# A change to a kernel

A Trainium2 kernel in raw Bass. Each change is traced through the code before it is run; then its result is given, and at the end why.

## The inputs

From the reference program:

~~~python
D_MODEL = 1024
BATCH = 1
SEQ = 256
DEPTH = 2
CHUNK = 64
EPS = 1e-6
CONV_CH = D_MODEL // 2
CONV_WIDTH = 31
GLA_HEADS = 4
GLA_DK = D_MODEL // 16
GLA_DV = D_MODEL // 8
GLA_GATE_RANK = 16
GLA_GATE_TAU = 16.0
FOX_HEADS = 16
FOX_HD = D_MODEL // FOX_HEADS
Q_BLOCK = 128
PEER_HEADS = 8
PEER_NKEYS = 128
PEER_N = PEER_NKEYS * PEER_NKEYS
PEER_QDIM = 256
PEER_TOPK = 16
PEER_TOKEN_BLOCK = 128
EVEN_IN = 2 * CONV_CH + 2 * GLA_HEADS * GLA_DK + 2 * GLA_HEADS * GLA_DV + GLA_GATE_RANK
ODD_IN = 3 * FOX_HEADS * FOX_HD + FOX_HEADS
DEPTH_2 = 1
HEAD_DIM = 64
NSA_HEADS = 8
NSA_KV_HEADS = 2
NSA_GROUP = NSA_HEADS // NSA_KV_HEADS
SB_HEADS = 8
CMP_BLOCK = 32
CMP_STRIDE = 16
CMP_HIDDEN = HEAD_DIM
SEL_BLOCK = 64
SEL_TOPK = 16
WINDOW = 512
NSA_QBLOCK = 64
SB_QBLOCK = 128
N_BUCKETS = 32
MAX_DISTANCE = 128
D_FF = 4 * D_MODEL
FORCED_BONUS = 1e4
NEG_BLOCK = -1e9
NEG_LOGIT = -1e30
Q_A_W = NSA_HEADS * HEAD_DIM
KV_A_W = NSA_KV_HEADS * HEAD_DIM
GATE_A_W = NSA_HEADS * 3
def setup_inputs(seed=0):
    out = dict(first_inputs(seed))
    for name, value in second_inputs(seed + 1).items():
        if name != "x":
            out[name + "_2"] = value
    return out
def setup_inputs(seed=0):
    import zlib
    import numpy as np
    out = dict(_drawn_inputs(seed))
    spreads = {}
    factors = {'ev_conv_ln_b': 5.232,
     'ev_gate_b': 3.277,
     'od_q_norm_g': 4.989,
     'od_k_norm_g': 5.228,
     'ffn_norm': 4.26,
     'rel_bias_2': 4.926,
     'norm1_g_2': 8.0,
     'norm2_g_2': 7.97,
     'cmp_pos_2': 3.343,
     'cmp_k_w1_2': 5.302,
     'cmp_k_w2_2': 5.366,
     'q_norm_g_2': 8.0,
     'k_norm_g_2': 8.0}
    for name, (base, spread) in spreads.items():
        noise = np.random.default_rng([zlib.crc32(name.encode()), seed]).standard_normal(out[name].shape)
        drawn = base * np.exp(spread * noise) if base else spread * noise
        out[name] = jnp.asarray(drawn.astype(out[name].dtype))
    for name, factor in factors.items():
        out[name] = (out[name] * factor).astype(out[name].dtype)
    return out
~~~

## The kernel

This version passes the check below. Parts that the changes do not touch are left out, as marked.

~~~python
from contextlib import ExitStack
import numpy as np
import concourse.bass as bass
import concourse.mybir as mybir
F32 = mybir.dt.float32
F32R = mybir.dt.float32r
U32 = mybir.dt.uint32
ALU = mybir.AluOpType
ACT = mybir.ActivationFunctionType
AX = mybir.AxisListType.X
T = 256
D = 1024
# ... lines 13 to 38 left out
NCST = _n
# ... lines 40 to 46 left out
NCOL = _n
# ... lines 48 to 50 left out
        lo, hi = CST[name]
# ... lines 52 to 98 left out
class Marks:
# ... lines 100 to 111 left out
    def of(self, name):
        return self.sem[TOLD_ON.get(name, name)]
class Done:
    def __init__(self, eng, ins, step):
        self.eng, self.ins, self.step = eng, ins, step
    def then_inc(self, name, *key):
        said = self.eng.marks.count(self.eng.name, name, key, self.step)
        if self.ins is not None:
            self.ins.then_inc(self.eng.marks.of(name), self.step)
        return said
class Engine:
    def __init__(self, name, marks, e):
        self.name, self.marks, self.e, self.seen, self.table = name, marks, e, {}, None
    def wait_ge(self, name, *key):
        if self.e is None:
            return
        sem, v = self.marks.of(name), self.marks.value[(name, *key)]
        if self.seen.get(sem.name, 0) < v:
            self.seen[sem.name] = v
            self.e.wait_ge(sem, v)
    def did(self, ins):
        return Done(self, ins, 1)
    def matmul(self, out, lhsT, rhs, start, stop, skip=False):
        return self.did(self.e and self.e.matmul(out, lhsT, rhs, start=start, stop=stop, skip_group_check=skip))
    def transpose(self, out, in_, identity):
        return self.did(self.e and self.e.transpose(out, in_, identity))
    def activation(self, out, in_, func, **kw):
        need = TABLE.get(func)
        if need and need != self.table:
            self.table = need
            if need == LNEXP and self.e:
                self.e.preload_act_table_set(need)
        return self.did(self.e and self.e.activation(out, in_, func, **kw))
# ... lines 145 to 149 left out
    def tensor_tensor(self, out, a, b, op):
        return self.did(self.e and self.e.tensor_tensor(out, a, b, op))
# ... lines 152 to 155 left out
    def scalar_tensor_tensor(self, out, a, s, b, op0, op1):
        return self.did(self.e and self.e.scalar_tensor_tensor(out=out, in0=a, scalar=s, in1=b, op0=op0, op1=op1))
    def tensor_copy(self, out, a):
        return self.did(self.e and self.e.tensor_copy(out, a))
# ... lines 160 to 175 left out
    def dma_start(self, out, in_):
        return Done(self, self.e and self.e.dma_start(out, in_), 16)
LNEXP = "natural_log_exp_and_others"
TABLE = {ACT.Exp: LNEXP, ACT.Ln: LNEXP, ACT.Gelu: "gelu", ACT.Silu: "silu_and_others", ACT.Sigmoid: "sigmoid"}
MUL, ADD, SUB, MAX, MIN, EQ = ALU.mult, ALU.add, ALU.subtract, ALU.max, ALU.min, ALU.is_equal
COPY = ACT.Copy
class Piece:
    def __init__(self, g, name, at, width, slot, before):
        self.g, self.name, self.at, self.width, self.slot, self.before = g, name, at, width, slot, before
# ... lines 185 to 190 left out
def flat(pieces):
    at, out = 0, []
    for w in pieces:
        out.append((at, w))
        at += 128 * w
# ... lines 196 to 198 left out
WEIGHTS = {
# ... lines 200 to 205 left out
def declare(nc, arrays):
    io = {}
    for name, a in arrays.items():
        io[name] = nc.dram_tensor(f"in_{name}", a.shape, F32, kind="ExternalInput").ap()
    io["out"] = nc.dram_tensor("out_0", (128, 8 * T), F32, kind="ExternalOutput").ap()
    io["fd_t"] = nc.dram_tensor("fd", (8 * 384,), F32, kind="Internal")
    io["fd"] = io["fd_t"].ap()
    io["xs"] = nc.dram_tensor("xs", (128, 2048), F32, kind="Internal").ap()
    return io
def program(nc, io):
    with ExitStack() as ctx:
        build(nc, io, ctx)
def build(nc, io, ctx):
    marks = Marks(nc, ctx)
    sb = lambda name, n: ctx.enter_context(nc.sbuf_tensor(name, [128, n], F32))
    chunks = lambda a, c: a.rearrange("p (c t) -> p c t", c=c)
    AR, XR, A = 22016, 6144, 3 * WSLOT
# ... lines 223 to 229 left out
    xTf, cst, col, small = sb("xT", 2048), sb("cst", NCST), sb("col", NCOL), sb("small", 1024)
    gtmp = sb("gtmp", 512).rearrange("p (n t) -> p n t", n=2)
    PS = ctx.enter_context(nc.psum_tensor("PS", [128, 8, 512], F32))
    def in_f32r(name, lo, n):
        return nc.alloc_sbuf_tensor_at(f"r_{name}", [128, n], F32R, offset=mem_at + 4 * (A + lo))
    hhi = in_f32r("hhi", AR, 2048)
    hlo = nc.alloc_sbuf_tensor_at("r_hlo", [128, 2048], F32R, offset=hT_at)
# ... lines 237 to 242 stand in the diff
    xT, hT = chunks(xTf[:, :], 8), chunks(hTf[:, :], 8)
    def C(name, rows=128):
        lo, hi = CST[name]
        return cst[0:rows, lo:hi]
    def P(name, i=None):
        lo, hi = COL[name]
# ... lines 249 to 253 left out
    cs, mod = small[:, 528:536], small[:, 536:584]
    pieces, parts, uses = [], [], {}
    ring = {"n": 0, "holds": [None] * NW}
    def piece(name, p):
        at, w = flat(WEIGHTS[name])[p]
        slot = ring["n"] % NW
        ring["n"] += 1
        pieces.append(Piece(len(pieces), name, at, w, slot, ring["holds"][slot]))
# ... lines 262 to 277 left out
    def cut_R(name, p):
        x = uses[name, p]
        w = chunks(wring[x.slot][:, 0:x.width], 8)
# ... lines 281 to 283 left out
    def sh(n):
        p = parts[n]
        return SH[n % 2][:, 0:p.a * p.b].rearrange("p (a b) -> p a b", a=p.a)
    def sl(n):
        p = parts[n]
        return SL[n % 2][:, 0:p.a * p.b].rearrange("p (a b) -> p a b", a=p.a)
    def load(sp, x):
        if x.before:
            sp.wait_ge(*done(x.before))
        src = io[x.name][x.at:x.at + 128 * x.width].rearrange("(p f) -> p f", p=128)
        sp.dma_start(wring[x.slot][:, 0:x.width], src).then_inc(f"w{x.slot}", x.g)
    def hi(ac, n):
# ... lines 296 to 298 left out
        ac.activation(sh(n), parts[n].raw, COPY).then_inc("hi", n)
    def lo(ve, n):
        ve.wait_ge("hi", n)
        ve.tensor_tensor(sl(n), parts[n].raw, sh(n).bitcast(F32), SUB).then_inc("lo", n)
    emptied = [None] * 8
    def mm_T(pe, n, out, s, start=True, stop=True, after_norm=None, after=None, k0=0):
        h, l = sh(n), sl(n)
        a = parts[n].a
        pe.wait_ge("hi", n)
        for k in range(a):
            if after_norm is not None:
                pe.wait_ge("hhi", after_norm, k)
            elif after:
                pe.wait_ge(after[0], k0 + k)
            pe.matmul(out, h[:, k, :], s[0][:, k0 + k, :], start and k == 0, False)
            if after_norm is not None:
                pe.wait_ge("hloP" if k % 4 == 3 else "hlo", after_norm, k)
            elif after:
                pe.wait_ge(after[1], k0 + k)
            pe.matmul(out, h[:, k, :], s[1][:, k0 + k, :], False, False)
# ... lines 319 to 324 stand in the diff
            pe.wait_ge(*emptied[b])
        mm_T(pe, n, PS[0:parts[n].b, b, 0:256], (hhiv, hlov), after_norm=after_norm)
        emptied[b] = evicted
    def block_R(pe, ns, banks, evicted):
        for _ in parts_R(pe, ns, banks, evicted):
            pass
    def parts_R(pe, ns, banks, evicted):
        for u, n in enumerate(ns):
            h, l = sh(n), sl(n)
# ... lines 334 to 344 left out
            last.then_inc("wdone", n)
# ... lines 346 to 351 left out
    def square(ac, k, c, into=None):
        ac.wait_ge(*x_ready(k, c))
        ac.activation((hT if into is None else into)[:, c, :], xT[:, c, :], ACT.Square).then_inc("sq", k, c)
    def square_sum(pe, k, c, of=None):
        if c == 0 and emptied[0]:
            pe.wait_ge(*emptied[0])
        pe.wait_ge("sqP" if k == 0 and c >= 4 else "sq", k, c)
        last = pe.matmul(PS[:, 0, 0:256], ones, (hT if of is None else of)[:, c, :], c == 0, c == 7)
# ... lines 360 to 362 left out
    def norm_ac(ac, k, shift=None):
# ... lines 364 to 366 left out
        ac.activation(rr_, rr_, ACT.Exp, scale=-0.5).then_inc("rr", k)
        for c in range(8):
            ac.wait_ge("hP" if c % 4 == 3 else "h", k, c)
            if shift is None or c % 4 == 3:
                ac.activation(hhiv[:, c, :], hT[:, c, :], COPY).then_inc("hhi", k, c)
            else:
                ac.activation(hhiv[:, c, :], hT[:, c, :], ACT.Identity, bias=shift(c)).then_inc("hhi", k, c)
    def norm_ve(ve, k, n, gain, shift=None):
        lo(ve, n)
        ve.wait_ge("rr", k)
        def low(c):
            ve.wait_ge("hhi", k, c)
            if shift is None:
                ve.tensor_tensor(hlov[:, c, :], hT[:, c, :], hhiv[:, c, :].bitcast(F32), SUB).then_inc("hlo", k, c)
            else:
                ve.scalar_tensor_tensor(hlov[:, c, :], hT[:, c, :], shift(c), hhiv[:, c, :].bitcast(F32), ADD, SUB).then_inc("hlo", k, c)
        own = (0, 1, 2, 4, 5, 6)
        for i, c in enumerate(own):
            ve.scalar_tensor_tensor(hT[:, c, :], xT[:, c, :], gain(c), rr_, MUL, MUL).then_inc("h", k, c)
# ... lines 386 to 388 left out
    def norm_po(po, k, gain, shift=None):
        po.wait_ge("rr", k)
        for c in (3, 7):
            h = hT[:, c, :]
            po.wait_ge(*po.tensor_tensor(h, xT[:, c, :], rr_, MUL).then_inc("scaledP"))
            if shift is None:
                po.tensor_scalar(h, h, gain(c), MUL).then_inc("hP", k, c)
            else:
                po.tensor_scalar(h, h, gain(c), MUL, shift(c), ADD).then_inc("hP", k, c)
        for c in (3, 7):
            po.wait_ge("hhi", k, c)
            po.tensor_tensor(hlov[:, c, :], hT[:, c, :], hhiv[:, c, :].bitcast(F32), SUB).then_inc("hloP", k, c)
    rrT, restart = small[:, 600:602], small[:, 640:896]
    def gained_hi(ac, k, c, dst, gain):
        ac.wait_ge(*x_ready(k, c))
        ac.activation(dst[:, c, :], xT[:, c, :], ACT.Identity, scale=gain(c)).then_inc("ghi", k, c)
    def gained_lo(ve, k, c, dst, hi_, gain):
        ve.wait_ge("ghi", k, c)
        ve.scalar_tensor_tensor(dst[:, c, :], xT[:, c, :], gain(c), hi_[:, c, :].bitcast(F32), MUL, SUB).then_inc("glo", k, c)
    def gained_block(pe, n, b, s, k, evicted, sums, squares=None):
# ... lines 409 to 426 left out
        pe.matmul(out, h[:, 7, :], s[1][:, 7, :], False, True).then_inc("wdone", n)
# ... lines 428 to 432 left out
        ac.activation(rr_, rr_, ACT.Exp, scale=-0.5).then_inc("rr", k)
# ... lines 434 to 440 left out
    def turned_scale(ac, k, b):
        ac.wait_ge("rrTp", k)
        ac.activation(rrT, PS[:, b, 0:2], COPY).then_inc("rrT", k)
    def head_norm_ac(ac, src, w, sq, r, banks, key, after):
        for i in after:
            ac.wait_ge(*i)
        ac.activation(sq[:, 0:w], src, ACT.Square).then_inc("hn_sq", key)
# ... lines 448 to 453 left out
    def head_norm_pe(pe, w, sq, banks, key):
        for i in range(0, w, 512):
# ... lines 456 to 459 left out
            pe.matmul(PS[:, b, 0:m], C("bd64"), sq[:, i:i + m], True, True).then_inc("hn_ss", key, i)
# ... lines 461 to 486 left out
    gatef, rTf, yf, qkf, of, o2 = (take(1024) for _ in range(6))
    gate, rT, y, qk = (chunks(a, 4) for a in (gatef, rTf, yf, qkf))
# ... lines 489 to 522 left out
    def even_po(po):
# ... lines 524 to 526 left out
        for c in range(4, 8):
            po.wait_ge(f"x{c // 2}", 0)
            po.tensor_tensor(first_squares[:, c, :], xT[:, c, :], xT[:, c, :], MUL).then_inc("sqP", 0, c)
# ... lines 530 to 534 left out
        for c in range(4):
            po.wait_ge("sig", c)
            po.tensor_tensor(gate[:, c, :], gate[:, c, :], rr_, MUL).then_inc("gate_s", c)
        for i, (c, w) in enumerate(TAPPED):
# ... lines 539 to 543 left out
            po.tensor_tensor(y[:, c, :], y[:, c, :] if w > 1 else tapped[(i - 1) % 8], tapped[i % 8], ADD).then_inc("convP", c, w)
    def even_ac(ac):
        ac.dma_start(col[:, :], io["cols"]).then_inc("col", 0)
        ac.dma_start(cst[:, 0:256], io["cst"][:, 0:256]).then_inc("one", 0)
# ... lines 548 to 558 left out
        def evict(n):
            ac.wait_ge("wdone", n)
# ... lines 561 to 570 left out
        for c in range(2):
            ac.wait_ge("gate", c)
# ... lines 573 to 576 left out
        ac.activation(w1, w1, ACT.Ln, bias=onet).then_inc("softplus", 0)
# ... lines 578 to 648 left out
        ac.activation(o2, o2, ACT.Exp, scale=-0.5).then_inc("orr", 0)
# ... lines 650 to 665 left out
        ac.activation(mean, mean, ACT.Exp, scale=-0.5).then_inc("rstd", 0)
# ... lines 667 to 693 left out
    def even_ve(ve):
# ... lines 695 to 754 left out
        ve.wait_ge(*ve.scalar_tensor_tensor(bf, bf, 0.0, w1, MIN, SUB).then_inc("dveC"))
# ... lines 756 to 840 left out
        ve.wait_ge(*ve.scalar_tensor_tensor(of, of, P("glag", 0), o2, MUL, MUL).then_inc("dveC"))
        ve.wait_ge("silu_r", 0)
        ve.tensor_tensor(yTf[:, 1024:2048], of, rTf, MUL).then_inc("yb", 0)
# ... lines 844 to 881 left out
    def residual_out(ve, c):
        ve.wait_ge("wdone", EV_OUT[8 + c])
        ve.tensor_tensor(xT[:, c, :], PS[:, c, 0:256], xT[:, c, :], ADD).then_inc("x", 0, c)
    def even_pe(pe):
# ... lines 886 to 919 left out
        for n in range(1, 9):
# ... lines 921 to 923 left out
            if n == 1:
                pe.wait_ge("gw2", 0)
                pe.wait_ge("scaled_e", 0)
                for c in range(2):
                    bank_wait(pe, 6 + c)
                    pe.matmul(PS[:, 6 + c, 0:256], gw2[:, 128 * c:128 * c + 128], glr[0:16, :], True, True).then_inc("gate", c)
# ... lines 930 to 1017 left out
    qTb = [chunks(take(1024), 4) for _ in range(2)]
# ... lines 1019 to 1048 left out
    x_squares = chunks(arena[:, 10240:12288], 8)
    def peer(layer):
# ... lines 1051 to 1061 left out
        def table(name, j):
            i = raw_tile(io[f"{name}{layer}"][131072 * j:131072 * j + 131072].rearrange("(p f) -> p f", p=128))
            n = part(raw[i % 4].rearrange("p (c e) -> p c e", c=8), (f"raw{i % 4}", layer, i))
            tiles[i].append(("lo", n))
# ... lines 1066 to 1068 left out
        for j in range(128):
            if j < 127:
                V.append(table("v", j + 1))
            if layer == 0 and 4 <= j < 124 and (j - 4) % 2 == 0 and (j - 4) % 10 < 8:
                pc, q = (j - 4) // 10, (j - 4) % 10 // 2
                at, w = flat(WEIGHTS["ada"])[pc]
                i = raw_tile(io["ada"][at:at + 128 * w].rearrange("(p f) -> p f", p=128)[:, 1024 * q:1024 * q + 1024])
# ... lines 1076 to 1083 left out
        def peer_sp(sp):
            for p in range(4):
                load(sp, uses[f"wq{layer}", p])
            if layer:
                sp.wait_ge("x", k - 1, 7)
# ... lines 1089 to 1099 stand in the diff
                    sp.dma_start(xTf[:, :], io["xs"]).then_inc("x_in", layer)
# ... lines 1101 to 1107 stand in the diff
            for g in range(64):
                s = 4 * (g % 2)
                po.wait_ge("eT", layer, g // 32)
                if g >= 2:
                    po.wait_ge("prod", layer, g - 2)
# ... lines 1113 to 1116 left out
        def peer_ac(ac):
            qs = [n for p in WQ for n in p]
            for i, n in enumerate(qs):
                p, j = i // 4, i % 4
                if i + 1 < len(qs):
                    hi(ac, n + 1)
# ... lines 1123 to 1135 stand in the diff
                    score_copies(ac, p - 1)
            hi(ac, U[0])
            score_copies(ac, 3)
            for j in range(128):
# ... lines 1140 to 1143 left out
                if j in (C_FROM - 1, C_FROM):
# ... lines 1145 to 1147 left out
                    for i in range(3):
                        ac.activation(eT[i][:, w], PS[:, 4 + t, 128 * i:128 * i + 128], COPY)
                    for i in range(2):
                        d = ac.activation(eT[3 + i][:, w], PS[:, 4 + t, 128 * i:128 * i + 128], COPY, scale=-1.0)
                    d.then_inc("eT", layer, t)
                    if t == 0:
                        ac.wait_ge("x_out", layer)
                        hots_ac(ac, 0)
                        hots_ac(ac, 1)
                for g in GROUPS[j - 1] if j else []:
                    ac.wait_ge("prod", layer, g)
                    ac.activation(av[:, j:128, 4 * g:4 * g + 4], PS[:, 4 + g % 4, :].rearrange("p (t j) -> p j t", t=4)[:, j:128, :],
                                  COPY).then_inc("placed", layer, g)
# ... lines 1161 to 1164 left out
                ac.wait_ge("wdone", U[j])
# ... lines 1166 to 1185 left out
            for i in (0, 2):
                ac.wait_ge("mixed", layer, i)
                ac.activation(mixed[:, i, :], PS[:, 4 + i, :], COPY).then_inc("rows_a", layer, i)
# ... lines 1189 to 1207 left out
        def coef_high(ac, j):
            if j >= 3:
                ac.wait_ge("wdone", V[j - 3])
# ... lines 1211 to 1216 left out
            ac.activation(CH[j % 3][:, :], av[:, j, :], COPY).then_inc("c_hi", layer, j)
# ... lines 1218 to 1231 left out
        def choices(ve):
            g, s = GT.rearrange("p (h k) -> p h k", h=16), SC.rearrange("p (h k) -> p h k", h=16)
            for t in range(2):
# ... lines 1235 to 1239 left out
                ve.wait_ge(*ve.tensor_copy(f16, i16).then_inc("dveC"))
                ve.wait_ge(*ve.tensor_scalar(f16[:, :, 0:16], f16[:, :, 0:16], 128.0, MUL).then_inc("dveC"))
                yield 6
                for dst, src in ((cand, v16), (ecand, f16)):
                    off = 0
                    for i0, i1, n in ((0, 1, 16), (1, 2, 8), (2, 3, 5), (3, 4, 4), (4, 5, 3), (5, 8, 2), (8, 16, 1)):
# ... lines 1246 to 1249 left out
                        d = ve.tensor_tensor(dv, x, z, ADD)
# ... lines 1251 to 1264 left out
                d = ve.tensor_copy(p16f, p16).then_inc("dveC")
# ... lines 1266 to 1268 left out
                for h in range(8):
# ... lines 1270 to 1278 left out
                    d = ve.tensor_reduce(EF[:, 128 * t + 16 * h:128 * t + 16 * h + 16], hv, ADD).then_inc("dveC")
                    yield 10
            ve.wait_ge(*d)
            ve.wait_ge(*ve.tensor_copy(EI, EF).then_inc("dveC"))
            ve.tensor_scalar(E2.bitcast(U32), EI, 127, ALU.bitwise_and)
            ve.wait_ge(*ve.tensor_scalar(E1.bitcast(U32), EI, 7, ALU.logical_shift_right).then_inc("dveC"))
# ... lines 1285 to 1288 left out
            ve.wait_ge(*ve.tensor_reduce(st[:, 0:16], g, ADD).then_inc("dveC"))
            ve.wait_ge(*ve.reciprocal(st[:, 16:32], st[:, 0:16]).then_inc("dveC"))
            ve.tensor_tensor(g, g, st[:, 16:32].rearrange("p (h o) -> p h o", o=1).broadcast_to([128, 16, 16]), MUL).then_inc("gates", layer)
            yield 10
        COST = 2 * (16 * 15 + 6 + 28 + 8 * 13 + 8 * 30) + 25
# ... lines 1294 to 1307 stand in the diff
                if g >= 2:
                    ve.wait_ge("prod", layer, g - 2)
                ve.wait_ge("eT", layer, g // 32)
                n = 4 * g + 3
                if g % 4 != 1:
# ... lines 1313 to 1321 left out
            for j in range(128):
                if j == C_FROM:
                    ve.wait_ge("x_out", layer)
# ... lines 1325 to 1355 left out
            for c in range(8):
                ve.wait_ge("turned", layer, c)
                ve.tensor_tensor(xT[:, c, :], PS[:, c, 0:256], xT[:, c, :], ADD).then_inc("x", k, c)
# ... lines 1359 to 1362 left out
        def modulation_ve(ve, j):
# ... lines 1364 to 1367 left out
            if q < 4:
# ... lines 1369 to 1376 left out
                else:
                    ve.wait_ge("ada", pc, q - 1)
                    d = ve.scalar_tensor_tensor(ada_sum, r_[:, 0:512], cs[:, 2 * q:2 * q + 1], ada_sum, MUL, ADD)
                ve.wait_ge(*d.then_inc("dveC"))
                ve.scalar_tensor_tensor(ada_sum, r_[:, 512:1024], cs[:, 2 * q + 1:2 * q + 2], ada_sum, MUL, ADD).then_inc("ada", pc, q)
            else:
                ve.wait_ge("ada_sum", pc)
                ve.tensor_tensor(mod[:, 4 * pc:4 * pc + 4], PS[:, pc % 4, 0:4], P("adab")[:, 4 * pc:4 * pc + 4], ADD).then_inc("mod", pc)
        def modulation_pe(pe, j):
# ... lines 1386 to 1394 left out
            emptied[b] = ("mod", pc)
        def peer_pe(pe):
            def score(p):
                pe.wait_ge("q", layer, p, 3)
                pe.wait_ge("keys", layer)
                for t in range(2):
                    b = 4 + 2 * (p % 2) + t
                    bank_wait(pe, b)
                    for j in range(4):
                        last = pe.matmul(PS[:, b, 128 * j:128 * j + 128], qTb[p % 2][:, j, 128 * t:128 * t + 128],
                                         keys[:, 4 * p + j, :], True, True)
                    last.then_inc("scored", layer, p, t)
                    emptied[b] = ("scores", layer, p, t)
            for i, n in enumerate(n for p in WQ for n in p):
                if i == 0:
# ... lines 1410 to 1416 stand in the diff
                if i % 4 == 3 and i >= 7:
                    score(i // 4 - 1)
            score(3)
            for j in range(128):
# ... lines 1421 to 1443 left out
            for j in range(128):
                h, l = (a(V[j]).rearrange("p c e -> p (c e)") for a in (sh, sl))
# ... lines 1446 to 1451 left out
                if j < 127:
# ... lines 1453 to 1460 left out
                    m.then_inc("wdone", V[j])
# ... lines 1462 to 1501 left out
    def soft_ac_b(ac, st, i, PT):
# ... lines 1503 to 1505 left out
        ac.activation(PT[i % 2], PS[:, 2 + i % 2, 0:384], COPY).then_inc("pt", st, i)
    def soft_ve_a(ve, st, i, L, sm, bias):
# ... lines 1508 to 1511 left out
        ve.wait_ge(*ve.tensor_tensor(l, PS[:, i % 2, 0:384], bias, ADD).then_inc("biased", st, i))
        ve.tensor_reduce(s[:, 0:1], l[:, 0:256], MAX, negate=True)
        ve.tensor_reduce(s[:, 1:2], l[:, 256:384], MAX, negate=True).then_inc("rowmax", st, i)
    def soft_ve_b(ve, st, i, L, sm, mult=None):
# ... lines 1516 to 1524 left out
    def odd():
# ... lines 1526 to 1549 left out
        sqk, rk, sq, r = (take(1024) for _ in range(4))
# ... lines 1551 to 1578 left out
        def out_ac(ac, dst, n, b):
            ac.wait_ge("wdone", n)
            ac.activation(dst, PS[:, b, 0:256], COPY).then_inc("out", n)
        def v_ac(ac, n, banks, p):
            ac.wait_ge("wdone", n)
            for t in range(2):
                ac.activation(v[:, t, 512 * p:512 * p + 512], PS[:, banks[t], :], ACT.Identity, scale=rrT[:, t:t + 1]).then_inc("out", n, t)
        def square_ac(ac, src, sq, last, key):
# ... lines 1587 to 1589 left out
            ac.activation(sq, src, ACT.Square).then_inc("hn_sq", key)
# ... lines 1591 to 1612 left out
        def odd_ac(ac):
# ... lines 1614 to 1639 left out
            def split_high(c):
                ac.wait_ge("oT", c)
                ac.wait_ge("wdone", NV2[3])
                ac.activation(hhiv[:, c, :], oT[:, c, :], COPY).then_inc("ohi", c)
            for s in range(9):
# ... lines 1645 to 1654 left out
                if s:
                    c = s - 1
                    ac.wait_ge("pv", "od", 2 * c + 1)
                    ac.activation(oT[:, c, :], PS[:, 4 + c % 2, 0:256], COPY).then_inc("oT", c)
# ... lines 1659 to 1687 left out
        def half_add(ve, n):
            ve.wait_ge("wdone", OUT[0][n])
            ve.tensor_tensor(xT[:, n, :], PS[:, 6 + n % 2, 0:256], xT[:, n, :], ADD).then_inc("xh", n)
        def odd_ve(ve):
            ve.wait_ge("x", 1, 7)
            ve.tensor_scalar(qg, P("qg", 0), 0.125, MUL).then_inc("qg", 0)
            ve.tensor_tensor(two[:, :], ident[:, 0:16], ident[:, 32:48], ADD).then_inc("two", 0)
            def scaled(i):
                n = MAIN[i]
                ve.wait_ge("wdone", n)
# ... lines 1698 to 1702 left out
            for i, n in enumerate(MAIN + MORE[0:2]):
# ... lines 1704 to 1707 left out
                if i == 7:
                    ve.wait_ge("softplus", 1)
                    ve.wait_ge(*ve.scalar_tensor_tensor(f2[0:16, :], z16, 0.0, f1[0:16, :], MIN, SUB).then_inc("dveC"))
                    ve.wait_ge(*ve.tensor_scalar(f2[0:16, :], f2[0:16, :], -1.0, MUL).then_inc("dveC"))
                    ve.wait_ge(*ve.tensor_tensor_scan(z16, C("ones", 16)[:, 0:1].broadcast_to([16, 256]), f2[0:16, :], 0.0, MUL, ADD).then_inc("dveC"))
                    ve.wait_ge("zero", "cz")
                    ve.wait_ge(*ve.tensor_copy(cz[0:16, 0:256], z16).then_inc("dveC"))
                    ve.wait_ge(*ve.tensor_tensor(cz[32:48, 0:256], z16, cz[0:16, 0:256].bitcast(F32), SUB).then_inc("dveC"))
# ... lines 1716 to 1766 left out
        def odd_pe(pe):
            for i, n in enumerate(NQ + NF + NK):
                if i == 0:
# ... lines 1770 to 1782 left out
                    last.then_inc("wdone", n)
# ... lines 1784 to 1843 left out
    def residual_add(ve, k, ns, c, gate=None):
        ve.wait_ge("wdone", ns[c])
        if gate is None:
            ve.tensor_tensor(xT[:, c, :], PS[:, c, 0:256], xT[:, c, :], ADD).then_inc("x", k, c)
        else:
            ve.scalar_tensor_tensor(xT[:, c, :], PS[:, c, 0:256], gate(c), xT[:, c, :], MUL, ADD).then_inc("x", k, c)
    def last():
# ... lines 1851 to 1885 left out
        qar = in_f32r("qa", o, 1024)
        qaf = take(1024)
        kvr = in_f32r("kv", o, 1024)
        kvTf = take(1024)
        qa, kvT = chunks(qaf, 4), chunks(kvTf, 4)
        vnsa = chunks(take(512), 2)
        ga = chunks(take(48), 2)
        qb, kb = chunks(take(1024), 4), chunks(take(1024), 4)
        vb = chunks(take(1024), 2)
        onr = in_f32r("on", o, 1024)
        onsa = chunks(take(1024), 4)
        osr = in_f32r("os", o, 1024)
        osbf = take(1024)
        osb = chunks(osbf, 4)
        ma_f, mb_f = take(2048), take(2048)
        ma, mb = chunks(ma_f, 8), chunks(mb_f, 8)
        sq, r = take(2048), take(1536)
# ... lines 1903 to 1909 left out
        hv = chunks(hid, 2)
# ... lines 1911 to 1920 left out
        A1 = [sq[:, 384 * i:384 * i + 384] for i in range(4)]
        A2 = [sq[:, 1536:1920], r[:, 0:384]]
        rq, rk = mb_f[:, 0:1024], mb_f[:, 1024:1536]
        pos = P("pos")
        cn, cok = chunks(C("cneg"), 2), chunks(C("cok"), 2)
        L3 = Lc.rearrange("p k t g c -> p (k t g) c")[:, :, 0:15]
        P3 = Pc.rearrange("p k t g c -> p (k t g) c")[:, :, 0:15]
        g5 = ga.rearrange("p t (h b) -> p t h b", b=3)
        items = [(c, hk, br) for c in range(4) for br in range(2) for hk in range(2)]
        hidr, hidl = ([in_f32r(f"h{w}{u}", at + 2048 * u, 2048) for u in range(3)] + [last_]
# ... lines 1931 to 1936 stand in the diff
        g2 = lambda c: gs2[:, c:c + 1]
        def last_sp(sp):
            for p in (1, 0, 2):
                load(sp, uses["in2", p])
            sp.wait_ge("bias", 0)
            sp.dma_start(io["fd"].rearrange("(h n) -> h n", h=8), Fv[0:8, :]).then_inc("fd_w", 0)
            sp.wait_ge("fd_w", 0)
            sp.dma_start(ma_f.rearrange("p (h n) -> p h n", h=8),
                         bass.AP(io["fd_t"], 0, [[1, 128], [384, 8], [1, 256]])).then_inc("fd_r", 0)
# ... lines 1946 to 1954 left out
        def last_po(po):
            po.wait_ge("gs", 2)
            norm_po(po, 4, lambda c: gs1[:, c:c + 1], lambda c: mod[:, c:c + 1])
            for j in range(7):
                po.wait_ge("up_n", j)
                po.wait_ge("up_s", j)
                po.tensor_tensor(hT[:, j, :], ma[:, j, :], mb[:, j, :], ADD).then_inc("mix", j)
                po.wait_ge("mixhi", j)
                po.tensor_tensor(hlov[:, j, :], hT[:, j, :], hhiv[:, j, :].bitcast(F32), SUB).then_inc("mixlo", j)
        def fill_ac(ac):
            for i, n in enumerate(FILL):
                b = 6 + i % 2
                if not 8 <= i < 11:
                    ac.wait_ge("wdone", n)
                if i < 4:
                    ac.activation(qb[:, i, :], PS[:, b, 0:256], COPY, scale=0.125).then_inc("out", n)
                elif i < 8:
                    ac.activation(kb[:, i - 4, :], PS[:, b, 0:256], COPY).then_inc("out", n)
                elif i == 11:
                    for t in range(2):
                        ac.activation(vb[:, t, :], PS[:, 6 + t, :], COPY).then_inc("out", n, t)
                elif 12 <= i < 20:
                    ac.wait_ge("flip", 3)
                    ac.activation(ma[:, i - 12, :], PS[:, b, 0:256], COPY).then_inc("out", n)
                elif i >= 20:
                    ac.activation(mb[:, i - 20, :], PS[:, b, 0:256], COPY).then_inc("out", n)
                hi(ac, NEXT[i + 2])
                yield
        def last_ac(ac):
            ac.wait_ge("bias_mm", 0)
            ac.activation(Fv[0:8, :], PS[0:8, 6, 0:384], COPY).then_inc("bias", 0)
# ... lines 1986 to 1988 left out
            for i, n in enumerate(FIRST):
                if i < 8:
                    ac.wait_ge("wdone", n)
                    ac.activation(kvT[:, i, :] if i < 4 else qa[:, i - 4, :], PS[:, FIRST_BANK[i], 0:256], COPY).then_inc("out", n)
                elif i == 11:
                    ac.wait_ge("wdone", n)
# ... lines 1995 to 1998 left out
                if i == 3:
                    ac.wait_ge("out", N1[3])
                    ac.activation(sq[:, 1024:1536], kvTf[:, 512:1024], ACT.Square).then_inc("hn_sq", "k12")
# ... lines 2002 to 2005 left out
                elif i == 7:
                    ac.wait_ge("out", N0[3])
                    ac.activation(sq[:, 0:1024], qaf, ACT.Square).then_inc("hn_sq", "qa")
# ... lines 2009 to 2020 left out
            def compressed_ac(i):
# ... lines 2022 to 2031 left out
                elif i == 5:
                    ac.wait_ge("PcTp", 0)
                    for hk in range(2):
                        ac.activation(PcT[:, hk, :, :].rearrange("p t n -> p (t n)"), PS[:, 5, 256 * hk:256 * hk + 256], COPY).then_inc("PcT", hk)
            for s in range(9):
# ... lines 2037 to 2052 left out
                if s and s % 2 == 0:
                    c = s // 2 - 1
                    ac.wait_ge("nsa", c)
                    ac.activation(onsa[:, c, :], PS[:, 4 + c % 2, 0:256], COPY).then_inc("onsa", c)
            def sigmoid(half, of, name):
                w = slice(1024 * half, 1024 * half + 1024)
                ac.wait_ge("out", (NA, NB)[name == "sig_b"][4 * half + 3])
                ac.activation(of[:, w], of[:, w], ACT.Sigmoid).then_inc(name, half)
            for s in range(5):
# ... lines 2062 to 2078 left out
                if s:
                    c = s - 1
                    ac.wait_ge("sb", 2 * c + 1)
                    ac.wait_ge(*ac.activation(osb[:, c, :], PS[:, 4 + c % 2, 0:256], COPY).then_inc("osb", c))
                    ac.activation(qar[:, 256 * c:256 * c + 256], osb[:, c, :], COPY).then_inc("oshi", c)
                if s < 4:
                    ac.wait_ge("onsa", 3)
                    ac.activation(kvr[:, 256 * s:256 * s + 256], onsa[:, s, :], COPY).then_inc("onhi", s)
            def mix_high(j):
                ac.wait_ge(*(("mix", j) if j < 7 else ("mix_last", 0)))
                ac.activation(hhiv[:, j, :], hT[:, j, :], COPY).then_inc("mixhi", j)
# ... lines 2090 to 2110 left out
            def hidden_high(i):
                ac.wait_ge("hid2", i)
                ac.activation(hidr[i // 8][:, 256 * (i % 8):256 * (i % 8) + 256], hidden[i], COPY).then_inc("hidhi", i)
# ... lines 2114 to 2129 left out
        def last_ve(ve):
# ... lines 2131 to 2133 left out
            ve.wait_ge("mod", 11)
            ve.scalar_tensor_tensor(gs1, mod[:, 8:16], 1.0, P("n1"), ADD, MUL).then_inc("gs", 1)
            ve.scalar_tensor_tensor(gs2, mod[:, 32:40], 1.0, P("n2"), ADD, MUL).then_inc("gs", 2)
# ... lines 2137 to 2190 left out
            def gates():
                gaf = ga.rearrange("p t n -> p (t n)")
                ve.wait_ge("out", N2[3], 1)
                ve.wait_ge(*ve.tensor_scalar(gaf, gaf, 1.0, ADD).then_inc("dveC"))
                ve.wait_ge(*ve.reciprocal(gaf, gaf).then_inc("dveC"))
            def compressed(i):
# ... lines 2197 to 2208 left out
                elif i == 3:
                    ve.wait_ge("lc", 0)
                    for hk in range(2):
                        d = ve.tensor_tensor(Lc[:, hk, :, :, 0:15].rearrange("p t g c -> p (t g) c"),
                                             PS[:, 5 - hk, 0:128].rearrange("p (n c) -> p n c", c=16)[:, :, 0:15],
                                             BC[:, hk, :, :, 0:15].rearrange("p t g c -> p (t g) c"), ADD).then_inc("lcS", hk)
                    ve.wait_ge(*d)
                    ve.wait_ge(*ve.tensor_reduce(cm[:, 0:16], L3, MAX).then_inc("dveC"))
                    ve.tensor_tensor(L3, L3, cm[:, 0:16].rearrange("p (n o) -> p n o", o=1).broadcast_to([128, 16, 15]), SUB).then_inc("Lc", 0)
                elif i == 4:
# ... lines 2219 to 2224 left out
                    ve.wait_ge(*ve.tensor_reduce(cm[:, 0:16], L3, ADD).then_inc("dveC"))
                    ve.wait_ge(*ve.tensor_scalar(cm[:, 0:16], cm[:, 0:16], 1e-30, MAX).then_inc("dveC"))
# ... lines 2227 to 2257 left out
            for s in range(5):
                for i in (2 * s, 2 * s + 1) if s < 4 else ():
                    ve.wait_ge("log1p", i)
                    ve.scalar_tensor_tensor(A1[i % 4], PS[:, i % 4, 0:384], 0.0, A1[i % 4], MAX, ADD).then_inc("softz", i)
# ... lines 2262 to 2270 left out
            for i in range(16):
                j = i // 2
                ve.wait_ge("wdone", UPS_N[i])
# ... lines 2274 to 2282 left out
            ve.tensor_tensor(hT[:, 7, :], ma[:, 7, :], mb[:, 7, :], ADD).then_inc("mix_last", 0)
# ... lines 2284 to 2287 left out
            shift = mod[:, 24:32].rearrange("p (c o) -> p c o", o=1)
            ve.memset(wideh[:, :, 257:258].bitcast(F32), 0.0)
            ve.memset(widel[:, :, 257:258].bitcast(F32), 0.0)
            ve.wait_ge(*ve.tensor_copy(wideh[:, :, 256:257], shift).then_inc("dveC"))
            ve.tensor_tensor(widel[:, :, 256:257], shift, wideh[:, :, 256:257].bitcast(F32), SUB).then_inc("shift_cut", 0)
            for c in range(1, 8):
                residual_add(ve, 4, OUT2, c - 1, lambda c: mod[:, 16 + c:17 + c])
# ... lines 2295 to 2299 left out
            residual_add(ve, 4, OUT2, 7, lambda c: mod[:, 16 + c:17 + c])
            for c in (6, 7):
                gained_lo(ve, 5, c, widel[:, :, 0:256], wideh[:, :, 0:256], g2)
            def hidden_low(i):
                r = slice(256 * (i % 8), 256 * (i % 8) + 256)
                ve.wait_ge("hidhi", i)
                ve.tensor_tensor(hidl[i // 8][:, r], hidden[i], hidr[i // 8][:, r].bitcast(F32), SUB).then_inc("hidlo", i)
            for i, n in enumerate(W1):
                lo(ve, n + 1)
                b = 1 + i % 7
                ve.wait_ge("wdone", n)
# ... lines 2311 to 2314 left out
                ve.tensor_copy(shifted[:, i:i + 1], PS[:, b, 256:257]).then_inc("scaled_w", i)
                if i:
                    hidden_low(i - 1)
                ve.wait_ge("relu", i)
# ... lines 2319 to 2330 stand in the diff
                block_T(pe, n, 6 + i % 2, ("out", n))
                yield
            yield from parts_R(pe, NVB, (6, 7), ("out", NVB[3]))
            for i, n in enumerate(NA + NB):
                block_T(pe, n, 6 + i % 2, ("out", n))
                yield
        def last_pe(pe):
# ... lines 2338 to 2356 left out
            for i, n in enumerate(N1 + N0):
# ... lines 2358 to 2360 left out
                if i == 5:
                    pe.wait_ge("hn_sq", "k12")
                    bank_wait(pe, 2)
                    pe.matmul(PS[:, 2, :], C("bd64"), sq[:, 1024:1536], True, True).then_inc("hn_ss", "k12", 0)
                    emptied[2] = ("hn_ln", "k12", 0)
            compress(0)
            for u, _ in enumerate(parts_R(pe, N2, (4, 5), ("out", N2[3]))):
                if u == 1:
                    head_norm_pe(pe, 1024, sq, (0, 1), "qa")
# ... lines 2370 to 2425 left out
            def values(p):
# ... lines 2427 to 2430 left out
                for hk in range(2):
                    pe.wait_ge("pt", "ns", 2 * p + hk)
                    at = 128 * br + 64 * hk
                    pe.matmul(PS[64 * hk:64 * hk + 64, b, 0:256], vnsa[:, 0, at:at + 64], PT[hk][:, 0:256], br == 0, False, skip=True)
                for hk in range(2):
                    at = 128 * br + 64 * hk
# ... lines 2437 to 2502 left out
            s3 = chunks(qar[:, :], 4), chunks(osr[:, :], 4)
            for j in range(8):
                bank_wait(pe, j % 4)
                mm_T(pe, UPN[j], PS[:, j % 4, 0:256], n3, after=None if j else ("onhi", "onlo"))
                emptied[j % 4] = ("up_n", j)
                bank_wait(pe, 4 + j % 4)
                mm_T(pe, UPS[j], PS[:, 4 + j % 4, 0:256], s3, after=None if j else ("oshi", "oslo"))
                emptied[4 + j % 4] = ("up_s", j)
            first2 = [(OUT2[c], PS[:, c, 0:256]) for c in range(2)]
            for c, (n, out) in enumerate(first2):
                bank_wait(pe, c)
                pe.wait_ge("hi", n)
                for k in range(7):
                    pe.wait_ge("mixhi", k)
                    pe.matmul(out, sh(n)[:, k, :], hhiv[:, k, :], k == 0, False)
                    pe.wait_ge("mixlo", k)
                    pe.matmul(out, sh(n)[:, k, :], hlov[:, k, :], False, False)
            for c, (n, out) in enumerate(first2):
                pe.wait_ge("mixhi", 7)
                pe.matmul(out, sh(n)[:, 7, :], hhiv[:, 7, :], False, False)
                pe.wait_ge("lo", n)
                for k in range(8):
                    pe.matmul(out, sl(n)[:, k, :], hhiv[:, k, :], False, False)
                pe.wait_ge("mixlo_last", 0)
                pe.matmul(out, sh(n)[:, 7, :], hlov[:, 7, :], False, True).then_inc("wdone", n)
                emptied[c] = ("x", 4, c)
            for c in range(2, 8):
                bank_wait(pe, c)
                mm_T(pe, OUT2[c], PS[:, c, 0:256], (hhiv, hlov))
# ... lines 2532 to 2535 left out
            for i, n in enumerate(W1):
# ... lines 2537 to 2539 left out
                else:
                    bank_wait(pe, b)
                    mm_T(pe, n, PS[:, b, 0:258], wide258)
                    emptied[b] = ("scaled_w", i)
            for c, ns in enumerate(W2):
                bank_wait(pe, c)
# ... lines 2546 to 2552 stand in the diff
    def sync(sp):
        for i in range(4):
            sp.dma_start(xTf[:, 512 * i:512 * i + 512], io["xT"][:, 512 * i:512 * i + 512]).then_inc(f"x{i}", 0)
        load(sp, pieces[0])
        load(sp, pieces[1])
        sp.dma_start(gw2, io["gw2"]).then_inc("gw2", 0)
        sp.dma_start(small[0:32, 512:520], io["rel"]).then_inc("rel", 0)
        sp.wait_ge(f"w{pieces[1].slot}", pieces[1].g)
        load(sp, pieces[2])
        sp.dma_start(cst[:, 256:], io["cst"][:, 256:]).then_inc("cst", 0)
        for s in stages:
            s[0](sp)
        for c in range(8):
            sp.wait_ge("x", 5, c)
            sp.dma_start(io["out"][:, 256 * c:256 * c + 256], xT[:, c, :]).then_inc("stored", c)
# ... lines 2568 to 2583 left out
    programs = (("sp", sync), ("po", gpsimd), ("ac", scalar), ("ve", vector), ("pe", tensor))
# ... lines 2585 to 2603 left out
        lo, hi = COL[name]
# ... lines 2605 to 2665 left out
~~~

## The check

Each version is built for the chip and then run in the instruction-level simulator with its race detector on. The run must end, and the outputs must be finite and agree with the reference within bounds. A version can fail by a data race, a semaphore race, a deadlock, NaN or inf, wrong values, a read of memory that it has not written, or a refusal by the build. The simulator fills memory that was never written with NaN and refuses most reads of bytes that still belong to an earlier tile. The race detector takes semaphore waits and drains, with what follows from them, as order. Queue order serves between TensorE's matmuls and transposes, except in the row-tile case below; on another engine it does not order a compute instruction's write after an earlier compute instruction's read, whatever the distance. It also counts as data races, when nothing orders them, two engines on one PSUM bank and 32-partition quadrant, reads included; two matmuls from different row tiles of one tiling mode into one bank and quadrant; and two Pool instructions in which different Q7 cores both read or both write the same 16 partitions, the cores being counted from each operand's start partition. A wait on an engine's compute instruction covers its earlier compute instructions. Most reads of SBUF or PSUM bytes last written under another tensor's name are refused, padding included.

## Change 1, to the kernel above

~~~diff
--- before.py
+++ after.py
@@ -237,6 +237,7 @@
     hhi_raw_r = hhi[:, :].bitcast(F32)
     hhi_raw_f = arena[:, AR:AR + 2048]
     GH, GL = in_f32r("gh", 0, 2048), in_f32r("gl", 2048, 2048)
+    g_pairs = in_f32r("gp", 0, 4096)[:, :].rearrange("p (w x) -> p w x", w=2)
     SH, SL = ([in_f32r(f"s{w}{i}", AR + 2048 * (i + 1) + 1024 * (w == "l"), 1024) for i in range(2)] for w in "hl")
     hhiv, hlov = chunks(hhi[:, :], 8), chunks(hlo[:, :], 8)
     ghiv, glov = chunks(GH[:, :], 8), chunks(GL[:, :], 8)
@@ -319,6 +320,16 @@
         pe.wait_ge("lo", n)
         for k in range(a):
             last = pe.matmul(out, l[:, k, :], s[0][:, k0 + k, :], False, stop and k == a - 1)
+        last.then_inc("wdone", n)
+    def mm_pairs(pe, n, b, pair, first, start=True, stop=True):
+        h, l = sh(n), sl(n)
+        both = PS[:, b, :].rearrange("p (w t) -> p w t", w=2)
+        pe.wait_ge("hi", n)
+        for k in range(8):
+            pe.matmul(both, h[:, k, :], pair[:, :, 256 * k:256 * k + 256], start and k == 0, False)
+        pe.wait_ge("lo", n)
+        for k in range(8):
+            last = pe.matmul(PS[:, b, 0:256], l[:, k, :], first[:, k, :], False, stop and k == 7)
         last.then_inc("wdone", n)
     def block_T(pe, n, b, evicted, after_norm=None):
         if emptied[b]:
@@ -1089,11 +1100,12 @@
             else:
                 sp.wait_ge("wdone", EV_OUT[0])
             sp.dma_start(keysb, io[f"keys{layer}"].rearrange("(p f) -> p f", p=128)).then_inc("keys", layer)
-            sp.wait_ge("sq", k, 7)
-            sp.wait_ge("h", k, 6)
-            sp.wait_ge("hP", k, 7)
-            sp.dma_start(io["xs"], xTf[:, :]).then_inc("x_out", layer)
             for i, (src, freed, _) in enumerate(tiles):
+                if i == 4:
+                    sp.wait_ge("sq", k, 7)
+                    sp.wait_ge("h", k, 6)
+                    sp.wait_ge("hP", k, 7)
+                    sp.dma_start(io["xs"], xTf[:, :]).then_inc("x_out", layer)
                 if i == 140:
                     sp.wait_ge("prod", layer, 63)
                     sp.wait_ge("x_out", layer)
@@ -1101,7 +1113,7 @@
                 sp.wait_ge(*freed)
                 sp.dma_start(raw[i % 4], src).then_inc(f"raw{i % 4}", layer, i)
         gain = lambda c: P(f"f{layer}", c)
-        OWN = (0, 1, 2, 4, 5, 6)
+        NORMED = {2: 0, 3: 3, 4: 1, 5: 7, 6: 2, 8: 4, 10: 5, 12: 6}
         def peer_po(po):
             norm_po(po, k, gain)
             po.wait_ge("x_out", layer)
@@ -1123,13 +1135,14 @@
                 ac.wait_ge("wdone", n)
                 if p >= 2:
                     ac.wait_ge("scored", layer, p - 2, 1)
-                ac.activation(qTb[p % 2][:, j, :], PS[:, (i + 1) % 4, 0:256], COPY).then_inc("q", layer, p, j)
+                if i:
+                    ac.activation(qTb[p % 2][:, j, :], PS[:, (i + 1) % 4, 256:512], COPY).then_inc("q_half", layer, p, j)
                 if i == 0:
                     scale_ac(ac, k)
                 elif i == 2:
                     turned_scale(ac, k, 7)
-                if 1 <= i < 9:
-                    c = (*OWN, 3, 7)[i - 1]
+                if i in NORMED:
+                    c = NORMED[i]
                     ac.wait_ge("hP" if c % 4 == 3 else "h", k, c)
                     ac.activation(hhiv[:, c, :], hT[:, c, :], COPY).then_inc("hhi", k, c)
                 if j == 3 and p >= 1:
@@ -1294,14 +1307,22 @@
         def peer_ve(ve):
             for i, n in enumerate(n for p in WQ for n in p):
                 lo(ve, n + 1)
-                if 1 <= i < 7:
-                    c = OWN[i - 1]
+                if i in NORMED and NORMED[i] % 4 != 3:
+                    c = NORMED[i]
                     ve.wait_ge("rr", k)
                     ve.scalar_tensor_tensor(hT[:, c, :], xT[:, c, :], gain(c), rr_, MUL, MUL).then_inc("h", k, c)
-                if 2 <= i < 8:
-                    c = OWN[i - 2]
+                if i - 1 in NORMED and NORMED[i - 1] % 4 != 3:
+                    c = NORMED[i - 1]
                     ve.wait_ge("hhi", k, c)
                     ve.tensor_tensor(hlov[:, c, :], hT[:, c, :], hhiv[:, c, :].bitcast(F32), SUB).then_inc("hlo", k, c)
+                p, j = i // 4, i % 4
+                q, of = qTb[p % 2][:, j, :], PS[:, (i + 1) % 4, 0:256]
+                if i:
+                    ve.wait_ge("q_half", layer, p, j)
+                    ve.tensor_tensor(q, of, q, ADD).then_inc("q", layer, p, j)
+                else:
+                    ve.wait_ge("wdone", n)
+                    ve.tensor_copy(q, of).then_inc("q", layer, p, j)
             pick, spent = choices(ve), 0
             def hots(g):
                 s = 4 * (g % 2)
@@ -1410,7 +1431,7 @@
                     gained_block(pe, n, 1, (ghiv, glov), k, ("q", layer, 0, 0), (7,) if layer else (6, 7))
                 else:
                     bank_wait(pe, (i + 1) % 4)
-                    mm_T(pe, n, PS[:, (i + 1) % 4, 0:256], (ghiv, glov))
+                    mm_pairs(pe, n, (i + 1) % 4, g_pairs, ghiv)
                     emptied[(i + 1) % 4] = ("q", layer, i // 4, i % 4)
                 if i == 1:
                     turn_scale(pe, k, 7)
@@ -1931,6 +1952,7 @@
                       for w, at, last_ in (("h", 1024, hhi), ("l", 7168, hlo)))
         hidden = [(arena[:, 7168:13312] if i < 24 else hTf)[:, 256 * (i % 24):256 * (i % 24) + 256] for i in range(32)]
         wideh, widel = (chunks(in_f32r(f"wide{w}", at, 2112)[:, :], 8) for w, at in (("h", 14912), ("l", 17024)))
+        hid_pairs = in_f32r("hidp", 1024, 12288)[:, :].rearrange("p (w x) -> p w x", w=2)
         wide258 = wideh[:, :, 0:258], widel[:, :, 0:258]
         rb = [arena[:, 19136 + 256 * i:19392 + 256 * i] for i in range(4)]
         shifted = arena[:, 20160:20192]
@@ -2319,12 +2341,17 @@
                 ve.tensor_tensor(hidden[i], rb[i % 4], rb[i % 4], MUL).then_inc("hid2", i)
             hidden_low(31)
             ends = [ns[3] for ns in W2]
+            def wide_residual(c):
+                gate = mod[:, 40 + c:41 + c]
+                ve.wait_ge("wdone", ends[c])
+                ve.wait_ge(*ve.scalar_tensor_tensor(xT[:, c, :], PS[:, c, 256:512], gate, xT[:, c, :], MUL, ADD).then_inc("dveC"))
+                ve.scalar_tensor_tensor(xT[:, c, :], PS[:, c, 0:256], gate, xT[:, c, :], MUL, ADD).then_inc("x", 5, c)
             for c, ns in enumerate(W2):
                 for n in ns:
                     if n != W2[0][0]:
                         lo(ve, n)
                 if c:
-                    residual_add(ve, 5, ends, c - 1, lambda c: mod[:, 40 + c:41 + c])
+                    wide_residual(c - 1)
             residual_add(ve, 5, ends, 7, lambda c: mod[:, 40 + c:41 + c])
         def fill_pe(pe):
             for i, n in enumerate(NQB + NKB):
@@ -2546,7 +2573,10 @@
                 for u, n in enumerate(ns):
                     pe.wait_ge("hidhi", 8 * u + 7)
                     pe.wait_ge("hidlo", 8 * u + 7)
-                    mm_T(pe, n, PS[:, c, 0:256], (chunks(hidr[u][:, :], 8), chunks(hidl[u][:, :], 8)), u == 0, u == 3)
+                    if u < 3 and c < 7:
+                        mm_pairs(pe, n, c, hid_pairs[:, :, 2048 * u:2048 * u + 2048], chunks(hidr[u][:, :], 8), u == 0, False)
+                    else:
+                        mm_T(pe, n, PS[:, c, 0:256], (chunks(hidr[u][:, :], 8), chunks(hidl[u][:, :], 8)), u == 0, u == 3)
                 emptied[c] = ("x", 5, c)
         return last_sp, last_po, last_ac, last_ve, last_pe
     stages = [(even_sp, even_po, even_ac, even_ve, even_pe), peer(0), odd(), peer(1), last()]
~~~

### Trace

1. Hunks in order.
- `g_pairs`: a new tensor `r_gp`, 4096 f32r columns at arena offset 0, over `GH` (`r_gh`, 0..2047) and `GL` (`r_gl`, 2048..4095).
- `mm_pairs`: eight matmuls of 512 columns over a whole bank, then eight of 256 columns on the low half; `wdone`.
- `peer_sp`: the `x_out` store moves from before tile 0 to before tile 4.
- `OWN` becomes `NORMED`, a map from step to chunk.
- `peer_ac`: copies the high half (256:512) for i ≥ 1, with `q_half`; `hhi` follows `NORMED`.
- `peer_ve`: `h` and `hlo` follow `NORMED`; Vector now writes `q`.
- `peer_pe`: `mm_pairs` for i ≥ 1.
- `last`: `hid_pairs` (`r_hidp`, offset 1024, 12288 columns) over `r_h…` and `r_l…`.
- `last_ve`: `wide_residual` for c 0..6. `last_pe`: `mm_pairs` for u < 3 and c < 7.

2. Arithmetic of `mm_pairs`. View `w=2` of 4096 columns gives pair[:,0,x] = column x (`GH`) and pair[:,1,x] = column 2048+x (`GL`). For k=0 the moving operand is columns 0:256 and 2048:2304; for k=7 it is 1792:2048 and 3840:4096. The low half gets hi·hi, the high half hi·lo, then `l` times `first` joins the low half. Their sum holds the same three products as `mm_T`. The output is 512 fp32, exactly one bank, as the Trainium skill's PSUM page allows. Start at k=0 clears and overwrites the whole bank, so neither half keeps stale data.

3. Is the missing stop on columns 256:512 a hardware fault? The PSUM page says `last_mm` has no observable effect. What the group check makes of a 512-column start closed by a 256-column stop is not shown; the neighbouring use of `skip=True` shows such a check exists. This stays a small risk.

4. Do Scalar, Vector and TensorE clash on a query bank? At i=1, bank 2: PE ends with `wdone` n. Scalar does `ac.wait_ge("wdone", n)`, reads 256:512 and signals `q_half`. Vector waits `q_half` before reading 0:256 of the same bank. PE at i=5 does `bank_wait` on the `q` of i=1. The three are in a chain. i=0 uses the untouched `gained_block` and one `tensor_copy` after `wdone`.

5. Steps of the normed chunks. i=2: Vector writes h c0, Scalar waits it and writes hhi c0; i=3: Vector waits hhi c0. i=6: c2; i=12: c6, hlo at 13. Chunks 3 and 7 come from Pool at i=3 and 5. All eight chunks occur and the last hlo falls before i=15. Can Vector's new `q_half` wait close a cycle? At i=6 Vector has h c2 issued before waiting `q_half`; Scalar sends `q_half` before waiting `h`, and `hi(n+1)` comes earlier still. No cycle. At i=7 Scalar does `score_copies(0)`; PE's `score(0)` waits `q` (0,3), which Vector gave at i=3. That proceeds too.

6. Is `qTb` overwritten while read? At i=8 (p=2) Scalar waits `scored` (0,1) before writing `qTb[0]`, and Vector's in-place add follows through `q_half`. PE then waits `q` (p,3), which covers Vector's earlier three. At i=0 Vector writes with only `wdone`; the bytes' earlier users are in left-out lines.

7. Moved `x_out`. Vector still issues c6 last, so `("h", k, 6)` covers its other chunks; `hP` 7 and `sq` 7 stay. The four loads put in front wait on `freed`; the raw addresses and those conditions are left out. The store is still before the reload at i=140, which keeps its own wait.

8. Who writes the bytes of `g_pairs`, under which name? `gained_hi` writes `dst[:, c, :]` and `gained_lo` likewise, and the views are `ghiv, glov = chunks(GH[:, :], 8), chunks(GL[:, :], 8)`: names `r_gh` and `r_gl`. No printed or added line writes through `r_gp`. The first reader is PE at i=1 in peer(0): `pe.matmul(both, h[:, k, :], pair[:, :, ...])`, with `pair` = `g_pairs`. The values are there and ordered, since `gained_block` consumed all chunks of `ghiv` and `glov` at i=0. But the check refuses most reads of bytes last written under another tensor's name. All 512 columns read at k=0 were last written as `r_gh` or `r_gl`. `in_f32r` calls `alloc_sbuf_tensor_at` with a fresh name each time, so `r_gp` is a distinct tensor, not a view.

9. Does the passing code read across names anywhere printed? `hidden` is written and read through `arena` or `hTf`; `hidr`, `hidl`, `wideh`, `hhi` and `hlo` are each written through the handle that is later read, and even the zero columns go through `wideh[...].bitcast(F32)` instead of `arena`. The printed lines keep one name for writer and reader, so nothing contradicts the rule.

10. `hid_pairs` repeats the pattern. Columns 1024..7167 belong to `hidr[0..2]`, 7168..13311 to `hidl[0..2]`; w=1 starts 6144 later, at 7168, so the geometry is right. Writes go by `hidr[i // 8]` and `hidl[i // 8]`, the read by `r_hidp`. Same mismatch, later in the run.

11. `wide_residual`: c=0..6 read both halves after `wdone` of `ends[c]`, with a `dveC` wait between the two updates of xT; each has one PSUM input. u=3 goes through `mm_T` without start into 0:256 and adds to the low half; the high half keeps u=0..2. c=7 uses `mm_T` throughout and `residual_add`. The sums are complete.

12. Weighing. The ordering, bank use and arithmetic hold on the printed lines; the group check and the hidden `freed` conditions are lesser doubts. The certain mismatch is that of step 8: peer(0)'s second query matmul reads through `r_gp` what was written as `r_gh` and `r_gl`, met on every schedule. The forecast is a refused read there.

Verdict before the run: it reads memory that it has not written, or goes out of bounds (chance of passing: 35 in 100).

### Result

The version read memory that it had not written, or went out of bounds.

~~~text
RuntimeError: Attempt to read data for sbuf tensor r_gp_53 (id: 17) accessed memory that's potentially conflicting with
  - r_gh_51 (line 234, 
~~~

## Trying a fix

Step 8 found it: the refused read is of r_gp_53 (id: 17), the `g_pairs` operand. Its bytes were last written as r_gh_51, made at line 234 in `in_f32r`. GL is likewise exposed, and `hid_pairs` repeats the slip. Writers and readers need one shared allocation.

~~~diff
--- before.py
+++ after.py
@@ -237,6 +237,7 @@
     hhi_raw_r = hhi[:, :].bitcast(F32)
     hhi_raw_f = arena[:, AR:AR + 2048]
-    GH, GL = in_f32r("gh", 0, 2048), in_f32r("gl", 2048, 2048)
-    g_pairs = in_f32r("gp", 0, 4096)[:, :].rearrange("p (w x) -> p w x", w=2)
+    g_both = in_f32r("gp", 0, 4096)
+    GH, GL = g_both[:, 0:2048], g_both[:, 2048:4096]
+    g_pairs = g_both[:, :].rearrange("p (w x) -> p w x", w=2)
     SH, SL = ([in_f32r(f"s{w}{i}", AR + 2048 * (i + 1) + 1024 * (w == "l"), 1024) for i in range(2)] for w in "hl")
     hhiv, hlov = chunks(hhi[:, :], 8), chunks(hlo[:, :], 8)
@@ -1949,9 +1950,10 @@
         g5 = ga.rearrange("p t (h b) -> p t h b", b=3)
         items = [(c, hk, br) for c in range(4) for br in range(2) for hk in range(2)]
-        hidr, hidl = ([in_f32r(f"h{w}{u}", at + 2048 * u, 2048) for u in range(3)] + [last_]
-                      for w, at, last_ in (("h", 1024, hhi), ("l", 7168, hlo)))
+        hid_both = in_f32r("hidp", 1024, 12288)
+        hidr, hidl = ([hid_both[:, at + 2048 * u:at + 2048 * u + 2048] for u in range(3)] + [last_]
+                      for at, last_ in ((0, hhi), (6144, hlo)))
         hidden = [(arena[:, 7168:13312] if i < 24 else hTf)[:, 256 * (i % 24):256 * (i % 24) + 256] for i in range(32)]
         wideh, widel = (chunks(in_f32r(f"wide{w}", at, 2112)[:, :], 8) for w, at in (("h", 14912), ("l", 17024)))
-        hid_pairs = in_f32r("hidp", 1024, 12288)[:, :].rearrange("p (w x) -> p w x", w=2)
+        hid_pairs = hid_both[:, :].rearrange("p (w x) -> p w x", w=2)
         wide258 = wideh[:, :, 0:258], widel[:, :, 0:258]
         rb = [arena[:, 19136 + 256 * i:19392 + 256 * i] for i in range(4)]
~~~

`GH` and `GL` become slices of the tensor that `g_pairs` reads, and `hidr` and `hidl` for u below 3 become slices of `r_hidp`, so each pair is written and read under one name. Addresses stay the same: `r_hidp` column 6144 is arena column 7168. Risks left are hidden uses of the old handles, the accumulation-group check on the 512-column start closed over 256 columns, and the moved `x_out` store. None of them is contradicted by a printed line, so a pass is likelier than not. Chance of passing: 77 in 100.

The patched version passed the check.

The run confirms that shared handles in both places satisfy the check; it was not run on a chip. The patch gives the reader and writers one name while addresses, instructions and waits stay the same, so it only quiets the check. It gives up no overlap and no part of the change. The `hid_both` hunk was not tested alone, so its need is not proven. No other printed place shows the slip.

## Why change 1 failed

The rule comes from the check's text: most reads of SBUF or PSUM bytes last written under another tensor's name are refused. Before the change, `mm_T` read through `ghiv` and `glov`, the same views that the writers `gained_hi` and `gained_lo` use, so the names agreed. The printed code places the same values at the same bytes either way, so only the checker objects; a chip was not run.

The trace in hindsight. Step 8 decided it, and step 10 named the second mismatch, `hid_pairs`, which the patched version removes as well. One name in step 1 is wrong: `in_f32r(f"h{w}{u}", ...)` names the tensors under `hid_pairs` `r_hh0` to `r_hh2` and `r_hl0` to `r_hl2`, so there is no `r_l…`; the verdict does not rest on it. For the simulator and builder only, the pass also settles step 3's doubt about a 512-column start closed by a 256-column stop, and the doubts of steps 6 and 7, which rested on left-out lines: the earlier users of `qTb` and the `freed` conditions. That code stands unchanged in the patched version.

To carry over. When a change adds a tensor over bytes that existing tensors hold, check under which name those bytes were last written before the first read through the new one. Views of one allocation share a name; a second `alloc_sbuf_tensor_at` over the same bytes does not.
